# A change to a kernel

A Trainium2 kernel in Tile for eight cores. Each change is traced through the code before it is run; then its result is given, and at the end why.

## The inputs

From the reference program:

~~~python
D_MODEL = 2048
BATCH = 1
SEQ = 512
DEPTH = 1
HEAD_DIM = 128
N_DIFF_HEADS = 8
N_NA_HEADS = 8
DIFF_HALF = HEAD_DIM // 2
DIFF_WIDTH = N_DIFF_HEADS * HEAD_DIM
NA_WIDTH = N_NA_HEADS * HEAD_DIM
MIX_WIDTH = DIFF_WIDTH + NA_WIDTH
IN_COLS = 3 * DIFF_WIDTH + 3 * NA_WIDTH
ROT_DIM = DIFF_HALF // 4
ROPE_THETA = 500000.0
GRID_W = 64
WIN_H = 8
WIN_W = 16
D_FF = 4 * D_MODEL
Q_BLOCK = 128
EPS = 1e-5
NEG_INF = -1e30
kernel_name = "hymba_diffattn_natten_sqrelu_encoder"
_drawn_inputs = setup_float32
def setup_float32(seed: int = 0) -> dict:
    key = jax.random.key(0)
    ks = jax.random.split(key, 16)
    f32 = jnp.float32
    x = jax.random.normal(ks[0], (BATCH, SEQ, D_MODEL), f32)
    norm_mix_g = 1.0 + 0.02 * jax.random.normal(ks[1], (DEPTH, D_MODEL), f32)
    w_in = jax.random.normal(ks[2], (DEPTH, D_MODEL, IN_COLS), f32) * D_MODEL ** -0.5
    lambda_q1 = 0.1 * jax.random.normal(ks[3], (DEPTH, DIFF_HALF), f32)
    lambda_k1 = 0.1 * jax.random.normal(ks[4], (DEPTH, DIFF_HALF), f32)
    lambda_q2 = 0.1 * jax.random.normal(ks[5], (DEPTH, DIFF_HALF), f32)
    lambda_k2 = 0.1 * jax.random.normal(ks[6], (DEPTH, DIFF_HALF), f32)
    diff_subln_g = 1.0 + 0.02 * jax.random.normal(ks[7], (DEPTH, HEAD_DIM), f32)
    na_rel_bias = 0.02 * jax.random.normal(ks[8], (DEPTH, N_NA_HEADS, 2 * WIN_H - 1, 2 * WIN_W - 1), f32)
    w_out = jax.random.normal(ks[9], (DEPTH, MIX_WIDTH, D_MODEL), f32) * MIX_WIDTH ** -0.5
    norm_mlp_g = 1.0 + 0.02 * jax.random.normal(ks[10], (DEPTH, D_MODEL), f32)
    w_up = jax.random.normal(ks[11], (DEPTH, D_MODEL, D_FF), f32) * D_MODEL ** -0.5
    w_down = jax.random.normal(ks[12], (DEPTH, D_FF, D_MODEL), f32) * D_FF ** -0.5
    norm_final_g = 1.0 + 0.02 * jax.random.normal(ks[13], (D_MODEL,), f32)
    return {"x": x, "norm_mix_g": norm_mix_g, "w_in": w_in,
            "lambda_q1": lambda_q1, "lambda_k1": lambda_k1,
            "lambda_q2": lambda_q2, "lambda_k2": lambda_k2,
            "diff_subln_g": diff_subln_g, "na_rel_bias": na_rel_bias,
            "w_out": w_out, "norm_mlp_g": norm_mlp_g, "w_up": w_up,
            "w_down": w_down, "norm_final_g": norm_final_g}
def setup_float32(seed=0):
    import zlib
    import numpy as np
    out = dict(_drawn_inputs(seed))
    spreads = {}
    factors = {'norm_mix_g': 2.732,
     'lambda_q1': 3.842,
     'lambda_k1': 2.79,
     'lambda_q2': 200.0,
     'diff_subln_g': 13.976,
     'na_rel_bias': 37.3,
     'norm_mlp_g': 9.719,
     'norm_final_g': 21.53}
    for name, (base, spread) in spreads.items():
        noise = np.random.default_rng([zlib.crc32(name.encode()), seed]).standard_normal(out[name].shape)
        drawn = base * np.exp(spread * noise) if base else spread * noise
        out[name] = __import__('jax').numpy.asarray(drawn.astype(out[name].dtype))
    for name, factor in factors.items():
        out[name] = (out[name] * factor).astype(out[name].dtype)
    return out
def setup_inputs():
    return {k: jnp.asarray(v).astype(jnp.bfloat16) for k, v in setup_float32(0).items()}
~~~

## The kernel

This version passes the check below. Lines that stand in the diff are not repeated here, as marked.

~~~python
import contextlib
import ml_dtypes
import numpy as np
from concourse import bass, mybir
BF = mybir.dt.bfloat16
F32 = mybir.dt.float32
ACT = mybir.ActivationFunctionType
ALU = mybir.AluOpType
AX = mybir.AxisListType
GROUP = [list(range(8))]
EPS = 1e-5
S, D = 512, 2048
NK = D // 128
MASKED = -1e30
CORES = ("core_a", "core_b", "hbm")
def input_shard_spec():
    return {
# ... lines 18 to 24 stand in the diff
def _tables():
    tok = np.arange(S)
    pos = (tok % 8) * 64 + tok // 8
    inv = 500000.0 ** (-np.arange(0, 16, 2, dtype=np.float32) / 16)
    ang = pos[:, None].astype(np.float32) * inv[None, :]
    cos = np.ones((128, S), np.float32)
    sin = np.zeros((128, S), np.float32)
    rot = np.zeros((128, 128), np.float32)
    for h in range(2):
        for d in range(16):
            p = 64 * h + d
            cos[p] = np.cos(ang[:, d % 8])
            sin[p] = np.sin(ang[:, d % 8])
            if d < 8:
                rot[p + 8, p] = -1.0
            else:
                rot[p - 8, p] = 1.0
    masks = []
    for base in (0, 16, 48):
        c = base + np.arange(128) // 8
        kc = base - 16 + np.arange(48)
        lo = np.clip(c - 8, 0, 48)
        inside = (kc[None, :] >= lo[:, None]) & (kc[None, :] < lo[:, None] + 16)
# ... lines 48 to 54 stand in the diff
def kernel(tc, ins, outs):
    nc = tc.nc
    out = outs[0]
    tab16, tab32 = _tables()
    c16 = nc.inline_tensor(tab16, name="c16")
    c32 = nc.inline_tensor(tab32, name="c32")
# ... lines 61 to 96 stand in the diff
            nc.sync.dma_start(out=xr[:, t, :], in_=_rows(x, t)[:, :, bass.ds(pid * 256, 256)])
        wu = []
        wuv = ins["w_up"].rearrange("o (kt p) c -> p (o kt) c", p=128)
        for q in range(4):
# ... lines 101 to 328 stand in the diff
                gather(cc, gx[h], x2g[h][:])
# ... lines 330 to 389 stand in the diff
~~~

## The check

Each version is built for the chip and then run in the instruction-level simulator with its race detector on. The run must end, and the outputs must be finite and agree with the reference within bounds. A version can fail by a data race, a semaphore race, a deadlock, NaN or inf, wrong values, a read of memory that it has not written, or a refusal by the build. The simulator fills memory that was never written with NaN and refuses most reads of bytes that still belong to an earlier tile. Tile gives a tile its slot at its first write; tiles of one tag take their slots in the order in which the code first writes them, while other ready work may be reordered; a deadlock over slots is found when the kernel is built. The race detector takes semaphore waits and drains, with what follows from them, as order. Queue order serves between TensorE's matmuls and transposes, except in the row-tile case below; on another engine it does not order a compute instruction's write after an earlier compute instruction's read, whatever the distance. It also counts as data races, when nothing orders them, two engines on one PSUM bank and 32-partition quadrant, reads included; two matmuls from different row tiles of one tiling mode into one bank and quadrant; and two Pool instructions in which different Q7 cores both read or both write the same 16 partitions, the cores being counted from each operand's start partition. A wait on an engine's compute instruction covers its earlier compute instructions. Most reads of SBUF or PSUM bytes last written under another tensor's name are refused, padding included.

## Change 1, to the kernel above

~~~diff
--- before.py
+++ after.py
@@ -18,7 +18,7 @@
         "na_rel_bias": (None, CORES, None, None),
         "w_out": (None, None, CORES),
         "w_up": (None, None, CORES),
-        "w_down": (None, CORES, None),
+        "w_down": (None, None, CORES),
         "norm_mlp_g": (None, CORES),
         "norm_final_g": (CORES,),
     }
@@ -48,7 +48,7 @@
         masks.append(np.where(inside, 0.0, MASKED)[::-1])
     ident = np.eye(128, dtype=np.float32)
     ones = np.ones((128, 128), np.float32)
-    half = np.concatenate([ident, rot, ones, cos, sin] + masks + [ident[::-1]], axis=1)
+    half = np.concatenate([ident, rot, ones, ident[::-1]] + masks + [cos, sin], axis=1)
     return half.astype(ml_dtypes.bfloat16), np.concatenate([ident, ones], axis=1)
 def _rows(ap2d, tile):
     return ap2d.rearrange("(r t c) d -> t c r d", r=8, t=4)[tile]
@@ -61,36 +61,58 @@
     pid = nc.sync.partition_id()
     x = ins["x"][0]
     w_in = ins["w_in"].rearrange("o (kt p) (s c) -> p (o kt) s c", p=128, s=6)
-    scratch = nc.dram_tensor("rel_bias_pad", [1, 512], BF)
+    E = mybir.EngineType
     with (
         tc.sbuf_pool(name="const", bufs=1) as cp,
         tc.sbuf_pool(name="wts", bufs=1) as wp,
         tc.sbuf_pool(name="work", bufs=1) as kp,
-        tc.sbuf_pool(name="comm", bufs=1) as mp,
         tc.psum_pool(name="ps", bufs=8) as pp,
+        tc.manual_schedule(engines={E.PE, E.Activation, E.DVE}),
     ):
         def bank(shape, dtype=F32):
             return pp.tile(shape, dtype, name="bank", tag="bank")
-        gd = mp.tile([128, 8, S], BF, name="gd")
-        gn = [mp.tile([128, 8, S // 2], BF, name=f"gn{h}") for h in range(2)]
-        gx = [mp.tile([128, 8, 2, S // 2], BF, name=f"gx{h}") for h in range(2)]
-        gs = mp.tile([128, 8, 4], F32, name="gs")
-        shared = [gd, *gn, *gx, gs]
+        def s4(shape, dtype, name):
+            return wp.tile(shape, dtype, name=name, tag="s4", bufs=10)
+        def g8(shape, dtype, name):
+            return wp.tile(shape, dtype, name=name, tag="g8", bufs=8)
+        def mm(o, a, b, start, stop):
+            nc.tensor.matmul(o, lhsT=a, rhs=b, start=start, stop=stop)
+        sem = {}
+        @contextlib.contextmanager
+        def opened(tiles, n=None):
+            with tc.collective(replica_groups=GROUP, shared_outs=[t[:] for t in tiles], sems=n or len(tiles)) as cc:
+                sem.update({id(t): s for t, s in zip(tiles, cc.sems)})
+                yield cc
+        def gather(cc, dst, src_ap, s=None):
+            s = s or sem[id(dst)]
+            ap = dst if isinstance(dst, bass.AP) else dst[:]
+            inc = cc.remote_dma_broadcast_einops(
+                ap, src_ap, remote_sem=s,
+                repeat="R p f -> S p R f" if len(ap.shape) == 3 else "R p m f -> S p R m f")
+            cc.wait_inc(s, inc, acquire=[ap])
+        ident = cp.tile([128, 128], BF, name="ident")
+        nc.sync.dma_start(out=ident[:], in_=c16[:, 0:128])
+        grow = cp.tile([16, 128], BF, name="grow")
+        nc.scalar.dma_start(out=grow[:], in_=ins["norm_mix_g"].rearrange("o (kt p) -> (o kt) p", p=128))
         xs = []
         for t in range(4):
-            xt = wp.tile([128, D], BF, name=f"x{t}", tag="s4", bufs=10)
+            xt = s4([128, D], BF, f"x{t}")
             nc.sync.dma_start(out=xt[:], in_=_rows(x, t))
             xs.append(xt)
+        t32 = cp.tile([128, 256], F32, name="t32")
+        nc.scalar.dma_start(out=t32[:], in_=c32[:, :])
+        t16 = cp.tile([128, tab16.shape[1] - 128], BF, name="t16")
+        nc.scalar.dma_start(out=t16[:], in_=c16[:, 128:])
         win = []
         for s in range(6):
-            w = wp.tile([128, NK, 128], BF, name=f"win{s}", tag="s4", bufs=10)
+            w = s4([128, NK, 128], BF, f"win{s}")
             for h in range(2):
                 nc.sync.dma_start(
                     out=w[:, h * 8 : h * 8 + 8, :],
                     in_=w_in[:, h * 8 : h * 8 + 8, s, bass.ds(pid * 128, 128)],
                 )
             win.append(w)
-        wo = wp.tile([128, NK, 256], BF, name="wo")
+        wo = g8([128, NK, 256], BF, "wo")
         nc.sync.dma_start(out=wo[:], in_=ins["w_out"].rearrange("o (kt p) c -> p (o kt) c", p=128))
         xr = wp.tile([128, 4, 256], BF, name="xr")
         for t in range(4):
@@ -101,228 +123,294 @@
             w = wp.tile([128, 4, 1024], BF, name=f"wu{q}", tag="s8", bufs=4)
             nc.sync.dma_start(out=w[:], in_=wuv[:, q * 4 : q * 4 + 4, :])
             wu.append(w)
-        wd = []
-        for k in range(8):
-            w = wp.tile([128, D], BF, name=f"wd{k}", tag="s4", bufs=10)
-            nc.sync.dma_start(out=w[:], in_=ins["w_down"][0, k * 128 : k * 128 + 128, :])
-            wd.append(w)
-        t16 = cp.tile([128, tab16.shape[1]], BF, name="t16")
-        nc.gpsimd.dma_start(out=t16[:], in_=c16[:, :])
-        t32 = cp.tile([128, 256], F32, name="t32")
-        nc.gpsimd.dma_start(out=t32[:], in_=c32[:, :])
-        ident, rot, ones = t16[:, 0:128], t16[:, 128:256], t16[:, 256:384]
-        cos, sin = t16[:, 384:896], t16[:, 896:1408]
-        mask = [t16[:, 1408 + 48 * i : 1456 + 48 * i] for i in range(3)]
-        flip = t16[:, 1552:1680]
+        rot, ones, flip = t16[:, 0:128], t16[:, 128:256], t16[:, 256:384]
+        mask = [t16[:, 384 + 48 * i : 432 + 48 * i] for i in range(3)]
+        cos, sin = t16[:, 528:1040], t16[:, 1040:1552]
         ident32, ones32 = t32[:, 0:128], t32[:, 128:256]
-        gmix = cp.tile([128, NK], BF, name="gmix")
-        nc.gpsimd.dma_start(out=gmix[:], in_=ins["norm_mix_g"].rearrange("o (kt p) -> p (o kt)", p=128))
-        gmlp = cp.tile([128, 2], BF, name="gmlp")
-        nc.gpsimd.dma_start(out=gmlp[:], in_=ins["norm_mlp_g"].rearrange("o (m p) -> p (o m)", p=128))
-        gsub = cp.tile([128, 1], BF, name="gsub")
-        nc.gpsimd.dma_start(out=gsub[:], in_=ins["diff_subln_g"].rearrange("o p -> p o"))
-        gfin = cp.tile([128, 256], BF, name="gfin")
-        nc.gpsimd.dma_start(out=gfin[:], in_=ins["norm_final_g"][:].partition_broadcast(128))
+        zrow = cp.tile([1, 512], BF, name="zrow")
+        nc.gpsimd.memset(zrow[:], 0.0)
+        nc.gpsimd.dma_start(out=zrow[:, 16 : 16 + 465], in_=ins["na_rel_bias"].rearrange("o h a b -> (o h) (a b)"))
         lams = cp.tile([128, 4, 64], BF, name="lams")
         for i, n in enumerate(("lambda_q1", "lambda_k1", "lambda_q2", "lambda_k2")):
             nc.gpsimd.dma_start(out=lams[:, i, :], in_=ins[n][0].partition_broadcast(128))
-        zrow = cp.tile([1, 512], BF, name="zrow")
-        nc.vector.memset(zrow[:], 0.0)
-        nc.gpsimd.dma_start(out=zrow[:, 16 : 16 + 465], in_=ins["na_rel_bias"].rearrange("o h a b -> (o h) (a b)"))
-        nc.gpsimd.dma_start(out=scratch[:, :], in_=zrow[:])
+        gsub = cp.tile([128, 1], BF, name="gsub")
+        nc.gpsimd.dma_start(out=gsub[:], in_=ins["diff_subln_g"].rearrange("o p -> p o"))
         braw = cp.tile([128, 8, 48], BF, name="braw")
+        za = zrow[:]
         for j in range(8):
-            src = bass.AP(scratch[:, :].tensor, 16 + j * 31 - 16, [[1, 16], [31, 8], [1, 48]])
+            src = bass.AP(za.tensor, za.offset + 16 + j * 31 - 16, [list(za.ap[0]), [1, 16], [31, 8], [1, 48]])
             nc.gpsimd.dma_start(out=braw[:, j, :], in_=src)
-        bias = []
-        for i in range(3):
-            b = cp.tile([128, 8, 48], BF, name=f"bias{i}")
-            nc.vector.tensor_tensor(b[:], braw[:], mask[i].unsqueeze(1).broadcast_to([128, 8, 48]), op=ALU.add)
-            bias.append(b)
+        gmlp = cp.tile([128, 2], BF, name="gmlp")
+        nc.gpsimd.dma_start(out=gmlp[:], in_=ins["norm_mlp_g"].rearrange("o (m p) -> p (o m)", p=128))
+        gfin = cp.tile([128, 256], BF, name="gfin")
+        nc.gpsimd.dma_start(out=gfin[:], in_=ins["norm_final_g"][:].partition_broadcast(128))
         epsc = cp.tile([128, 1], F32, name="epsc")
         nc.vector.memset(epsc[:], EPS)
-        gsub8 = cp.tile([128, 1], F32, name="gsub8")
-        nc.vector.tensor_scalar(gsub8[:], gsub[:], 0.8, None, ALU.mult)
-        gmix32 = cp.tile([128, NK], F32, name="gmix32")
-        nc.vector.tensor_copy(gmix32[:], gmix[:])
-        gmlp32 = cp.tile([128, 2], F32, name="gmlp32")
-        nc.vector.tensor_copy(gmlp32[:], gmlp[:])
-        lprod = cp.tile([128, 2, 64], F32, name="lprod")
-        nc.vector.tensor_tensor(lprod[:], lams[:, 0::2, :], lams[:, 1::2, :], op=ALU.mult)
-        ldot = cp.tile([128, 2], F32, name="ldot")
-        nc.vector.tensor_reduce(ldot[:], lprod[:], AX.X, ALU.add)
-        lexp = cp.tile([128, 2], F32, name="lexp")
-        nc.scalar.activation(lexp[:], ldot[:], ACT.Exp)
-        lam = cp.tile([128, 1], F32, name="lam")
-        nc.vector.scalar_tensor_tensor(lam[:], lexp[:, 0:1], 0.2, lexp[:, 1:2], ALU.add, ALU.subtract)
-        def gather(cc, dst, src_ap):
-                inc = cc.remote_dma_broadcast_einops(
-                    dst[:], src_ap, remote_sem=sem[id(dst)],
-                    repeat="R p f -> S p R f" if len(dst.shape) == 3 else "R p m f -> S p R m f")
-                cc.wait_inc(sem[id(dst)], inc, acquire=[dst[:]])
-        def scatter(cc, dst, src_ap):
-                inc = cc.remote_dma_broadcast_einops(
-                    dst[:], src_ap, remote_sem=sem[id(dst)], rearrange="R p S f -> S p R f")
-                cc.wait_inc(sem[id(dst)], inc, acquire=[dst[:]])
-        sem = {}
-        @contextlib.contextmanager
-        def opened(tiles):
-            with tc.collective(replica_groups=GROUP, shared_outs=[t[:] for t in tiles], sems=len(tiles)) as cc:
-                sem.update({id(t): s for t, s in zip(tiles, cc.sems)})
-                yield cc
-        with opened(shared) as cc:
-            xTs = [kp.tile([128, 4, S], BF, name=f"xT{q}", tag="x4", bufs=4) for q in range(4)]
+        gd = g8([128, 8, S], BF, "gd")
+        gn = g8([128, 8, S], BF, "gn")
+        gx = [wp.tile([128, 8, 2, S // 2], BF, name=f"gx{h}") for h in range(2)]
+        gs = wp.tile([128, 8, 4], F32, name="gs")
+        with opened([gd, gn, *gx, gs], 6) as cc:
+            sem_n = [sem[id(gn)], cc.sems[5]]
+            xTs = [g8([128, 8, S], BF, f"xT{q}") for q in range(2)]
             def xT(k):
-                return xTs[k // 4][:, k % 4, :]
+                return xTs[k // 8][:, k % 8, :]
+            psg = bank([128, NK], BF)
+            nc.tensor.transpose(psg[:], grow[:], ident[0:16, 0:16])
+            gmix32 = cp.tile([128, NK], F32, name="gmix32")
+            nc.vector.tensor_copy(gmix32[:], psg[:])
             xps = [bank([128, 2, S], BF) for _ in range(8)]
-            junk = kp.tile([128, D], BF, name="junk", tag="b4", bufs=4)
-            ss = kp.tile([128, 4], F32, name="ss")
+            ss = kp.tile([128, 5], F32, name="ss")
+            def sq_act(t, c0, c1, col):
+                junk = g8([128, D], BF, "junk")
+                nc.scalar.activation(junk[:, c0:c1], xs[t][:, c0:c1], ACT.Square, accum_out=ss[:, col : col + 1])
+            def sq_dve(t, c0, c1, col):
+                junk = g8([128, D], BF, "junk")
+                nc.vector.scalar_tensor_tensor(junk[:, c0:c1], xs[t][:, c0:c1], 1.0, xs[t][:, c0:c1], ALU.mult, ALU.mult, accum_out=ss[:, col : col + 1])
             for t in range(4):
                 for k in range(NK):
-                    nc.tensor.transpose(xps[k // 2][:, k % 2, t * 128 : t * 128 + 128], xs[t][:, k * 128 : k * 128 + 128], ident)
-                if t % 2 == 0:
-                    nc.scalar.activation(junk[:], xs[t][:], ACT.Square, accum_out=ss[:, t : t + 1])
+                    nc.tensor.transpose(xps[k // 2][:, k % 2, t * 128 : t * 128 + 128], xs[t][:, k * 128 : k * 128 + 128], ident[:])
+                if t == 3:
+                    sq_act(3, 0, D // 2, 3)
+                    sq_dve(3, D // 2, D, 4)
+                elif t % 2 == 0:
+                    sq_act(t, 0, D, t)
                 else:
-                    junk2 = kp.tile([128, D], BF, name="junk2", tag="b4", bufs=4)
-                    nc.vector.scalar_tensor_tensor(junk2[:], xs[t][:], 1.0, xs[t][:], ALU.mult, ALU.mult, accum_out=ss[:, t : t + 1])
+                    sq_dve(t, 0, D, t)
             for k in range(NK):
                 if k % 2 == 0:
                     nc.scalar.activation(xT(k), xps[k // 2][:, k % 2, :], ACT.Copy, scale=gmix32[:, k : k + 1])
                 else:
                     nc.vector.tensor_scalar(xT(k), xps[k // 2][:, k % 2, :], gmix32[:, k : k + 1], None, ALU.mult)
+            nc.vector.tensor_tensor(ss[:, 3:4], ss[:, 3:4], ss[:, 4:5], op=ALU.add)
             lnv = kp.tile([128, 4], F32, name="lnv")
-            nc.scalar.activation(lnv[:], ss[:], ACT.Ln, bias=epsc[:], scale=1.0 / D)
+            nc.scalar.activation(lnv[:], ss[:, 0:4], ACT.Ln, bias=epsc[:], scale=1.0 / D)
             rstd = kp.tile([128, 4], F32, name="rstd")
             nc.scalar.activation(rstd[:], lnv[:], ACT.Exp, scale=-0.5)
-            def project(s):
-                ps = bank([128, S])
+            def project(s, ps, ks):
+                for k in ks:
+                    mm(ps[:], win[s][:, k, :], xT(k), k == 0, k == NK - 1)
+            def values(s, ps, t):
                 for k in range(NK):
-                    nc.tensor.matmul(ps[:], lhsT=win[s][:, k, :], rhs=xT(k), start=k == 0, stop=k == NK - 1)
-                return ps
-            def values(s, name):
-                ps = bank([128, 4, 128])
-                for t in range(4):
-                    for k in range(NK):
-                        nc.tensor.matmul(ps[:, t, :], lhsT=xT(k)[:, t * 128 : t * 128 + 128], rhs=win[s][:, k, :], start=k == 0, stop=k == NK - 1)
+                    mm(ps[:, t, :], xT(k)[:, t * 128 : t * 128 + 128], win[s][:, k, :], k == 0, k == NK - 1)
+            def values_out(ps, name):
                 v = kp.tile([128, 4, 128], BF, name=name)
                 nc.vector.tensor_tensor(v[:], ps[:], rstd[:].unsqueeze(2).broadcast_to([128, 4, 128]), op=ALU.mult)
                 return v
-            psq = project(0)
+            ps_dq = bank([128, S])
+            project(0, ps_dq, range(NK))
+            rawq = kp.tile([128, S], BF, name="rawq")
+            nc.scalar.activation(rawq[:], ps_dq[:], ACT.Copy, scale=0.125)
+            diag = kp.tile([128, 4, 128], F32, name="diag", tag="c2")
+            for t in range(4):
+                nc.vector.tensor_scalar(diag[:, t, :], ident32, rstd[:, t : t + 1], None, ALU.mult)
+            ps_dk = bank([128, S])
+            project(1, ps_dk, range(NK))
             psd = bank([128, S])
-            diag = kp.tile([128, 4, 128], F32, name="diag", tag="c2", bufs=1)
-            for t in range(4):
-                nc.vector.tensor_scalar(diag[:, t, :], ident32, rstd[:, t : t + 1], None, ALU.mult)
-                nc.tensor.matmul(psd[:, t * 128 : t * 128 + 128], lhsT=ones32, rhs=diag[:, t, :], start=True, stop=True)
+            for t in range(4):
+                mm(psd[:, t * 128 : t * 128 + 128], ones32, diag[:, t, :], True, True)
             rstdB = kp.tile([128, S], F32, name="rstdB")
             nc.scalar.copy(rstdB[:], psd[:])
+            rawk = kp.tile([128, S], BF, name="rawk")
+            nc.scalar.copy(rawk[:], ps_dk[:])
             cosr = kp.tile([128, S], F32, name="cosr")
             nc.vector.tensor_tensor(cosr[:], cos, rstdB[:], op=ALU.mult)
             sinr = kp.tile([128, S], F32, name="sinr")
             nc.vector.tensor_tensor(sinr[:], sin, rstdB[:], op=ALU.mult)
-            def rotary(ps, scale, name):
-                raw = kp.tile([128, S], BF, name="raw", tag="raw", bufs=1)
-                nc.scalar.activation(raw[:], ps[:], ACT.Copy, scale=scale)
+            def rotary(ps, raw, scale, name):
                 psr = bank([128, S])
-                nc.tensor.matmul(psr[:], lhsT=rot, rhs=raw[:], start=True, stop=True)
-                t1 = kp.tile([128, S], BF, name="t1", tag="t1", bufs=1)
+                mm(psr[:], rot, raw[:], True, True)
+                t1 = kp.tile([128, S], BF, name="t1", bufs=2)
                 nc.vector.scalar_tensor_tensor(t1[:], ps[:], scale, cosr[:], ALU.mult, ALU.mult)
-                t2 = kp.tile([128, S], BF, name="t2", tag="t2", bufs=1)
+                t2 = kp.tile([128, S], BF, name="t2", bufs=2)
                 nc.vector.tensor_tensor(t2[:], psr[:], sinr[:], op=ALU.mult)
                 o = kp.tile([128, S], BF, name=name)
                 nc.vector.tensor_tensor(o[:], t1[:], t2[:], op=ALU.add)
                 return o
-            dq = rotary(psq, 0.125, "dq")
-            psk = project(1)
-            dk = rotary(psk, 1.0, "dk")
-            dv = values(2, "dv")
-            AT = kp.tile([128, 4, S], BF, name="AT", tag="b4", bufs=4)
-            psO = bank([128, S])
-            for i in range(4):
+            ps_dv = bank([128, 4, 128])
+            values(2, ps_dv, 0)
+            dq = rotary(ps_dq, rawq, 0.125, "dq")
+            dk = rotary(ps_dk, rawk, 1.0, "dk")
+            for t in range(1, 4):
+                values(2, ps_dv, t)
+            dv = values_out(ps_dv, "dv")
+            lprod = cp.tile([128, 2, 64], F32, name="lprod")
+            nc.vector.tensor_tensor(lprod[:], lams[:, 0::2, :], lams[:, 1::2, :], op=ALU.mult)
+            ldot = cp.tile([128, 2], F32, name="ldot")
+            nc.vector.tensor_reduce(ldot[:], lprod[:], AX.X, ALU.add)
+            lexp = cp.tile([128, 2], F32, name="lexp")
+            nc.scalar.activation(lexp[:], ldot[:], ACT.Exp)
+            AT = g8([128, 4, S], BF, "AT")
+            dst = {}
+            def d_scores(i):
                 qs = slice(i * 128, i * 128 + 128)
-                P, st = [], kp.tile([128, 6], F32, name="st", bufs=2)
+                st = kp.tile([128, 6], F32, name="st", bufs=4)
                 pss = [bank([128, S]) for _ in range(2)]
+                P = [kp.tile([128, S], BF, name=f"p{h}", bufs=2) for h in range(2)]
                 for h in range(2):
                     hs = slice(64 * h, 64 * h + 64)
-                    nc.tensor.matmul(pss[h][:], lhsT=dq[hs, qs], rhs=dk[hs, :], start=True, stop=True)
+                    mm(pss[h][:], dq[hs, qs], dk[hs, :], True, True)
                 for h in range(2):
                     nc.vector.tensor_reduce(st[:, h : h + 1], pss[h][:], AX.X, ALU.max, negate=True)
-                    p = kp.tile([128, S], BF, name=f"p{h}", bufs=2)
-                    nc.scalar.activation(p[:], pss[h][:], ACT.Exp, bias=st[:, h : h + 1], accum_out=st[:, 2 + h : 3 + h])
-                    P.append(p)
+                    nc.scalar.activation(P[h][:], pss[h][:], ACT.Exp, bias=st[:, h : h + 1], accum_out=st[:, 2 + h : 3 + h])
+                dst[i] = st, P
+            def d_combine(i):
+                st, P = dst[i]
                 nc.vector.reciprocal(st[:, 4:6], st[:, 2:4])
                 nc.vector.tensor_scalar(P[1][:], P[1][:], st[:, 5:6], lam[:], ALU.mult, ALU.mult)
                 a = kp.tile([128, S], BF, name="a", bufs=2)
                 nc.vector.scalar_tensor_tensor(a[:], P[0][:], st[:, 4:5], P[1][:], ALU.mult, ALU.subtract)
+                dst[i] = a
+            def d_turn(i):
+                a = dst[i]
                 psT = bank([128, 4, 128], BF)
                 for k in range(4):
-                    nc.tensor.transpose(psT[:, k, :], a[:, k * 128 : k * 128 + 128], ident)
-                nc.scalar.copy(AT[:, :, qs], psT[:])
+                    nc.tensor.transpose(psT[:, k, :], a[:, k * 128 : k * 128 + 128], ident[:])
+                nc.scalar.copy(AT[:, :, i * 128 : i * 128 + 128], psT[:])
+            def d_values(i):
+                qs = slice(i * 128, i * 128 + 128)
                 for k in range(4):
-                    nc.tensor.matmul(psO[:, qs], lhsT=dv[:, k, :], rhs=AT[:, k, qs], start=k == 0, stop=k == 3)
+                    mm(psO[:, qs], dv[:, k, :], AT[:, k, qs], k == 0, k == 3)
+            d_scores(0)
+            lam = cp.tile([128, 1], F32, name="lam")
+            nc.vector.scalar_tensor_tensor(lam[:], lexp[:, 0:1], 0.2, lexp[:, 1:2], ALU.add, ALU.subtract)
+            gsub8 = cp.tile([128, 1], F32, name="gsub8")
+            nc.vector.tensor_scalar(gsub8[:], gsub[:], 0.8, None, ALU.mult)
+            gmlp32 = cp.tile([128, 2], F32, name="gmlp32")
+            nc.vector.tensor_copy(gmlp32[:], gmlp[:])
+            ps_nq = bank([128, S])
+            project(3, ps_nq, range(8))
+            d_scores(1)
+            project(3, ps_nq, range(8, NK))
+            d_combine(0)
+            nq = kp.tile([128, S], BF, name="nq")
+            nc.vector.scalar_tensor_tensor(nq[:], ps_nq[:], 128 ** -0.5, rstdB[:], ALU.mult, ALU.mult)
+            d_turn(0)
+            ps_nk = bank([128, S])
+            project(4, ps_nk, range(4))
+            d_scores(2)
+            psO = bank([128, S])
+            d_combine(1)
+            d_values(0)
+            project(4, ps_nk, range(4, 12))
+            d_turn(1)
+            d_scores(3)
+            d_combine(2)
+            project(4, ps_nk, range(12, NK))
+            d_values(1)
+            nk = kp.tile([128, S], BF, name="nk")
+            nc.vector.tensor_tensor(nk[:], ps_nk[:], rstdB[:], op=ALU.mult)
+            d_turn(2)
+            ps_nv = bank([128, 4, 128])
+            values(5, ps_nv, 0)
+            d_values(2)
+            d_combine(3)
+            bias = []
+            for i in range(3):
+                b = cp.tile([128, 8, 48], BF, name=f"bias{i}")
+                nc.gpsimd.tensor_tensor(b[:], braw[:], mask[i].unsqueeze(1).broadcast_to([128, 8, 48]), op=ALU.add)
+                bias.append(b)
+            nst = {}
+            def n_span(i):
+                chunks = [k for k in (i - 1, i, i + 1) if 0 <= k < 4]
+                return chunks, 128 * len(chunks)
+            def n_scores(i):
+                chunks, nkey = n_span(i)
+                k0 = chunks[0] * 128
+                u0 = 16 if i == 0 else 0
+                bm = bias[(0, 1, 1, 2)[i]]
+                ps = bank([128, S])
+                mm(ps[:, :nkey], nq[:, i * 128 : i * 128 + 128], nk[:, k0 : k0 + nkey], True, False)
+                mm(ps[:, :nkey], flip, bm[:, :, u0 : u0 + nkey // 8].rearrange("p j u -> p u j"), False, True)
+                st = kp.tile([128, 3], F32, name="stn", bufs=4)
+                nc.vector.tensor_reduce(st[:, 0:1], ps[:, :nkey], AX.X, ALU.max, negate=True)
+                p = kp.tile([128, 384], BF, name="pn", bufs=4)
+                nc.scalar.activation(p[:, :nkey], ps[:, :nkey], ACT.Exp, bias=st[:, 0:1], accum_out=st[:, 1:2])
+                nst[i] = st, p
+            def n_norm(i):
+                _, nkey = n_span(i)
+                st, p = nst[i]
+                nc.vector.reciprocal(st[:, 2:3], st[:, 1:2])
+                nc.vector.tensor_scalar(p[:, :nkey], p[:, :nkey], st[:, 2:3], None, ALU.mult)
+            def n_turn(i):
+                chunks, nkey = n_span(i)
+                st, p = nst[i]
+                psT = bank([128, 4, 128], BF)
+                for n in range(len(chunks)):
+                    nc.tensor.transpose(psT[:, n, :], p[:, n * 128 : n * 128 + 128], ident[:])
+                pT = kp.tile([128, 3, 128], BF, name="pT", bufs=2)
+                if i % 2:
+                    nc.scalar.copy(pT[:, : len(chunks), :], psT[:, : len(chunks), :])
+                else:
+                    nc.vector.tensor_copy(pT[:, : len(chunks), :], psT[:, : len(chunks), :])
+                nst[i] = pT
+            def n_values(i):
+                chunks, _ = n_span(i)
+                pT = nst[i]
+                if i % 2 == 0:
+                    nst["ps"] = bank([128, 2, 128])
+                psN = nst["ps"]
+                for n, k in enumerate(chunks):
+                    mm(psN[:, i % 2, :], nv[:, k, :], pT[:, n, :], n == 0, n == len(chunks) - 1)
+                if i % 2:
+                    h = i // 2
+                    nc.scalar.copy(mixn[:, h * 256 : h * 256 + 256], psN[:].rearrange("p a b -> p (a b)"))
+                    gather(cc, gn[:, :, h * 256 : h * 256 + 256], mixn[:, h * 256 : h * 256 + 256], sem_n[h])
+            mixn = kp.tile([128, S], BF, name="mixn")
+            n_scores(0)
+            d_turn(3)
+            values(5, ps_nv, 1)
+            n_scores(1)
+            n_norm(0)
+            d_values(3)
             sq = kp.tile([128, S], BF, name="sq")
             nc.scalar.square(sq[:], psO[:])
+            values(5, ps_nv, 2)
             psn = bank([128, S])
-            nc.tensor.matmul(psn[:], lhsT=ones, rhs=sq[:], start=True, stop=True)
-            lr = kp.tile([128, S], F32, name="lr", tag="d2", bufs=1)
+            mm(psn[:], ones, sq[:], True, True)
+            lr = kp.tile([128, S], F32, name="lr", tag="d2")
             nc.scalar.activation(lr[:], psn[:], ACT.Ln, bias=epsc[:], scale=1.0 / 128)
-            rr = kp.tile([128, S], F32, name="rr", tag="e2", bufs=1)
+            rr = kp.tile([128, S], F32, name="rr", tag="e2")
             nc.scalar.activation(rr[:], lr[:], ACT.Exp, scale=-0.5)
             mixd = kp.tile([128, S], BF, name="mixd")
             nc.vector.scalar_tensor_tensor(mixd[:], psO[:], gsub8[:], rr[:], ALU.mult, ALU.mult)
             gather(cc, gd, mixd[:])
-            psq = project(3)
-            nq = kp.tile([128, S], BF, name="nq")
-            nc.vector.scalar_tensor_tensor(nq[:], psq[:], 128 ** -0.5, rstdB[:], ALU.mult, ALU.mult)
-            psk = project(4)
-            nk = kp.tile([128, S], BF, name="nk")
-            nc.vector.tensor_tensor(nk[:], psk[:], rstdB[:], op=ALU.mult)
-            nv = values(5, "nv")
-            psN = bank([128, S])
-            mixn = kp.tile([128, S], BF, name="mixn")
-            for i in range(4):
-                qs = slice(i * 128, i * 128 + 128)
-                chunks = [k for k in (i - 1, i, i + 1) if 0 <= k < 4]
-                nkey = 128 * len(chunks)
-                k0 = chunks[0] * 128
-                u0 = 16 if i == 0 else 0
-                bm = bias[(0, 1, 1, 2)[i]]
-                ps = bank([128, S])
-                nc.tensor.matmul(ps[:, :nkey], lhsT=nq[:, qs], rhs=nk[:, k0 : k0 + nkey], start=True, stop=False)
-                nc.tensor.matmul(ps[:, :nkey], lhsT=flip, rhs=bm[:, :, u0 : u0 + nkey // 8].rearrange("p j u -> p u j"), start=False, stop=True)
-                st = kp.tile([128, 3], F32, name="stn", bufs=2)
-                nc.vector.tensor_reduce(st[:, 0:1], ps[:, :nkey], AX.X, ALU.max, negate=True)
-                p = kp.tile([128, 384], BF, name="pn", bufs=2)
-                nc.scalar.activation(p[:, :nkey], ps[:, :nkey], ACT.Exp, bias=st[:, 0:1], accum_out=st[:, 1:2])
-                nc.vector.reciprocal(st[:, 2:3], st[:, 1:2])
-                nc.vector.tensor_scalar(p[:, :nkey], p[:, :nkey], st[:, 2:3], None, ALU.mult)
-                psT = bank([128, 4, 128], BF)
-                for n in range(len(chunks)):
-                    nc.tensor.transpose(psT[:, n, :], p[:, n * 128 : n * 128 + 128], ident)
-                pT = kp.tile([128, 3, 128], BF, name="pT", bufs=2)
-                nc.scalar.copy(pT[:, : len(chunks), :], psT[:, : len(chunks), :])
-                for n, k in enumerate(chunks):
-                    nc.tensor.matmul(psN[:, qs], lhsT=nv[:, k, :], rhs=pT[:, n, :], start=n == 0, stop=n == len(chunks) - 1)
-                nc.scalar.copy(mixn[:, qs], psN[:, qs])
-                if i % 2:
-                    gather(cc, gn[i // 2], mixn[:, (i - 1) * 128 : (i + 1) * 128])
+            n_norm(1)
+            n_scores(2)
+            n_norm(2)
+            values(5, ps_nv, 3)
+            nv = values_out(ps_nv, "nv")
+            n_turn(0)
+            n_turn(1)
+            n_scores(3)
+            n_norm(3)
+            n_values(0)
+            n_values(1)
+            n_turn(2)
+            n_turn(3)
+            n_values(2)
+            n_values(3)
             psx = [[bank([128, S // 2]) for _ in range(2)] for _ in range(2)]
+            for h in range(2):
+                for m in range(2):
+                    ms = slice(m * 128, m * 128 + 128)
+                    for t in range(2):
+                        mm(psx[h][m][:, t * 128 : t * 128 + 128], xr[:, 2 * h + t, ms], ident[:], t == 0, False)
             for h in range(2):
                 hs = slice(h * 256, h * 256 + 256)
                 for m in range(2):
                     ms = slice(m * 128, m * 128 + 128)
                     for r in range(8):
-                        nc.tensor.matmul(psx[h][m][:], lhsT=wo[:, r, ms], rhs=gd[:, r, hs], start=r == 0, stop=False)
-                    for t in range(2):
-                        nc.tensor.matmul(psx[h][m][:, t * 128 : t * 128 + 128], lhsT=xr[:, 2 * h + t, ms], rhs=ident, start=False, stop=False)
-            x2T = kp.tile([128, 2, S], BF, name="x2T", tag="c2", bufs=1)
+                        mm(psx[h][m][:], wo[:, r, ms], gd[:, r, hs], False, False)
+            x2T = kp.tile([128, 2, S], BF, name="x2T", tag="c2")
             x2g = [kp.tile([128, 2, S // 2], BF, name=f"x2g{h}") for h in range(2)]
-            sq2 = kp.tile([128, 2, S], BF, name="sq2", tag="d2", bufs=1)
+            sq2 = kp.tile([128, 2, S], BF, name="sq2", tag="d2")
             for h in range(2):
                 hs = slice(h * 256, h * 256 + 256)
                 for m in range(2):
                     ms = slice(m * 128, m * 128 + 128)
                     for r in range(8):
-                        nc.tensor.matmul(psx[h][m][:], lhsT=wo[:, 8 + r, ms], rhs=gn[h][:, r, :], start=False, stop=r == 7)
+                        mm(psx[h][m][:], wo[:, 8 + r, ms], gn[:, r, hs], False, r == 7)
                     nc.vector.tensor_scalar(x2g[h][:, m, :], psx[h][m][:], gmlp32[:, m : m + 1], None, ALU.mult)
                     nc.scalar.copy(x2T[:, m, hs], psx[h][m][:])
                     nc.scalar.square(sq2[:, m, hs], psx[h][m][:])
@@ -330,60 +418,66 @@
             pst = bank([128, S])
             for t in range(4):
                 for m in range(2):
-                    nc.tensor.matmul(pst[:, t : t + 1], lhsT=sq2[:, m, t * 128 : t * 128 + 128], rhs=ones[:, 0:1], start=m == 0, stop=m == 1)
+                    mm(pst[:, t : t + 1], sq2[:, m, t * 128 : t * 128 + 128], ones[:, 0:1], m == 0, m == 1)
             part = kp.tile([128, 4], F32, name="part")
             nc.vector.tensor_copy(part[:], pst[:, 0:4])
             gather(cc, gs, part[:])
-            x2n = kp.tile([128, 4, 256], BF, name="x2n", tag="e2", bufs=1)
+            x2n = kp.tile([128, 4, 256], BF, name="x2n", tag="e2")
             psT = bank([128, 4, 256], BF)
             for t in range(4):
                 for m in range(2):
-                    nc.tensor.transpose(psT[:, t, m * 128 : m * 128 + 128], x2T[:, m, t * 128 : t * 128 + 128], ident)
+                    nc.tensor.transpose(psT[:, t, m * 128 : m * 128 + 128], x2T[:, m, t * 128 : t * 128 + 128], ident[:])
             nc.vector.tensor_copy(x2n[:], psT[:])
-            s2 = kp.tile([128, 4], F32, name="s2")
-            nc.vector.tensor_reduce(s2[:], gs[:].rearrange("p r t -> p t r"), AX.X, ALU.add)
-            nc.vector.tensor_scalar(s2[:], s2[:], 1.0 / D, EPS, ALU.mult, ALU.add)
-            r2 = kp.tile([128, 4], F32, name="r2")
-            nc.vector.reciprocal(r2[:], s2[:])
-            aT = kp.tile([128, 8, S], BF, name="aT")
+        wd = []
+        wdv = ins["w_down"][0].rearrange("(r m p) c -> m p r c", r=8, m=8)
+        for m in range(8):
+            w = s4([128, 8, 256], BF, f"wd{m}")
+            ld = nc.sync.dma_start(out=w[:], in_=wdv[m])
+            tc.add_manual_dep(ld.ins, cc.last_trigger.ins.name, mybir.DependencyInfo(mybir.DependencyClass.Sync, mybir.DependencyReason.DATA), reason="after the gathers")
+            wd.append(w)
+        ga = [[g8([128, 8, 2, S // 2], BF, f"ga{h}{q}") for q in range(4)] for h in range(2)]
+        with opened(ga[0] + ga[1]) as ca:
             for h in range(2):
-                hs = slice(h * 256, h * 256 + 256)
+                for q in range(4):
+                    a = kp.tile([128, 2, S // 2], BF, name="aq", bufs=2)
+                    for m2 in range(2):
+                        m = 2 * q + m2
+                        ps = bank([128, S // 2])
+                        for k in range(NK):
+                            mm(ps[:], wu[k // 4][:, k % 4, m * 128 : m * 128 + 128], gx[h][:, k // 2, k % 2, :], k == 0, k == NK - 1)
+                        u = kp.tile([128, S // 2], BF, name="u", bufs=3)
+                        nc.scalar.activation(u[:], ps[:], ACT.Relu)
+                        nc.vector.tensor_tensor(a[:, m2, :], u[:], u[:], op=ALU.mult)
+                    gather(ca, ga[h][q], a[:])
+                if h == 0:
+                    s2 = kp.tile([128, 4], F32, name="s2")
+                    nc.vector.tensor_reduce(s2[:], gs[:].rearrange("p r t -> p t r"), AX.X, ALU.add)
+                    nc.vector.tensor_scalar(s2[:], s2[:], 1.0 / D, EPS, ALU.mult, ALU.add)
+                    r2 = kp.tile([128, 4], F32, name="r2")
+                    nc.vector.reciprocal(r2[:], s2[:])
+        fg = [wp.tile([128, 8, 129], F32, name=f"fg{t}", tag="s8", bufs=4) for t in range(4)]
+        with opened(fg) as cf:
+            def finish(t):
+                fst = kp.tile([128, 2], F32, name="fst", bufs=2)
+                nc.vector.tensor_reduce(fst[:, 0:1], fg[t][:, :, 128:129].rearrange("p r o -> p (r o)"), AX.X, ALU.add)
+                nc.scalar.activation(fst[:, 1:2], fst[:, 0:1], ACT.Ln, bias=epsc[:], scale=1.0 / D)
+                nc.scalar.activation(fst[:, 0:1], fst[:, 1:2], ACT.Exp, scale=-0.5)
+                o = s4([128, 8, 256], BF, "o")
+                nc.vector.tensor_scalar(o[:], fg[t][:, :, 0:128].bitcast(BF), fst[:, 0:1], None, ALU.mult)
+                nc.sync.dma_start(out=_rows(out[0], t), in_=o[:].rearrange("p r c -> p (r c)"))
+            for t in range(4):
+                ts = slice((t % 2) * 128, (t % 2) * 128 + 128)
+                ps = bank([128, 256])
                 for m in range(8):
-                    ps = bank([128, S // 2])
-                    for k in range(NK):
-                        nc.tensor.matmul(ps[:], lhsT=wu[k // 4][:, k % 4, m * 128 : m * 128 + 128], rhs=gx[h][:, k // 2, k % 2, :], start=k == 0, stop=k == NK - 1)
-                    u = kp.tile([128, S // 2], BF, name="u", bufs=3)
-                    nc.scalar.activation(u[:], ps[:], ACT.Relu)
-                    nc.vector.tensor_tensor(aT[:, m, hs], u[:], u[:], op=ALU.mult)
-        rv = [kp.tile([128, 8, 256], BF, name=f"rv{t}", tag="x4", bufs=4) for t in range(4)]
-        fg = [wp.tile([128, 8, 129], F32, name=f"fg{t}", tag="s8", bufs=4) for t in range(4)]
-        with opened(rv + fg) as cb:
-            cf = cb
-            for t in range(4):
-                ts = slice(t * 128, t * 128 + 128)
-                y = kp.tile([128, 8, 256], BF, name="y", tag="b4", bufs=4)
-                for j in range(4):
-                    ps = bank([128, 8, 64])
-                    for k in range(8):
-                        nc.tensor.matmul(ps[:], lhsT=aT[:, k, ts], rhs=wd[k][:].rearrange("p (d s) -> p d s", d=8)[:, :, j * 64 : j * 64 + 64], start=k == 0, stop=k == 7)
-                    if j % 2:
-                        nc.vector.tensor_copy(y[:, :, j * 64 : j * 64 + 64], ps[:])
-                    else:
-                        nc.scalar.copy(y[:, :, j * 64 : j * 64 + 64], ps[:])
-                scatter(cb, rv[t], y[:])
-                red = kp.tile([128, 256], F32, name="red", bufs=2)
-                nc.vector.tensor_reduce(red[:], rv[t][:].rearrange("p r c -> p c r"), AX.X, ALU.add)
+                    for r in range(8):
+                        mm(ps[:], ga[t // 2][m // 2][:, r, m % 2, ts], wd[m][:, r, :], m == 0 and r == 0, m == 7 and r == 7)
                 x3 = kp.tile([128, 256], F32, name="x3", bufs=2)
-                nc.vector.scalar_tensor_tensor(x3[:], red[:], r2[:, t : t + 1], x2n[:, t, :], ALU.mult, ALU.add)
+                nc.vector.scalar_tensor_tensor(x3[:], ps[:], r2[:, t : t + 1], x2n[:, t, :], ALU.mult, ALU.add)
                 fs = kp.tile([128, 129], F32, name="fs", bufs=2)
                 junk3 = kp.tile([128, 256], BF, name="junk3", bufs=2)
                 nc.scalar.activation(junk3[:], x3[:], ACT.Square, accum_out=fs[:, 128:129])
                 nc.vector.tensor_tensor(fs[:, 0:128].bitcast(BF), x3[:], gfin[:], op=ALU.mult)
                 gather(cf, fg[t], fs[:])
-                fst = kp.tile([128, 2], F32, name="fst", bufs=2)
-                nc.vector.tensor_reduce(fst[:, 0:1], fg[t][:, :, 128:129].rearrange("p r o -> p (r o)"), AX.X, ALU.add)
-                nc.scalar.activation(fst[:, 1:2], fst[:, 0:1], ACT.Ln, bias=epsc[:], scale=1.0 / D)
-                nc.scalar.activation(fst[:, 0:1], fst[:, 1:2], ACT.Exp, scale=-0.5)
-                o = kp.tile([128, 8, 256], BF, name="o", tag="b4", bufs=4)
-                nc.vector.tensor_scalar(o[:], fg[t][:, :, 0:128].bitcast(BF), fst[:, 0:1], None, ALU.mult)
-                nc.sync.dma_start(out=_rows(out[0], t), in_=o[:].rearrange("p r c -> p (r c)"))
+                if t:
+                    finish(t - 1)
+            finish(3)
~~~

### Trace

1. The diff in order.
- `input_shard_spec`: `w_down` is now sharded on its last axis.
- `_tables`: the columns of `half` are reordered.
- Prologue: the DRAM scratch goes; `manual_schedule` over PE, Activation and DVE comes in; pool `comm` goes; tag `g8` (8 slots) takes `wo`, `gd`, `gn`, `xT`, `junk`, `AT` and `ga`; `gn` becomes one tile with two semaphores.
- Loads: `ident` and `t16` are split, `grow` replaces `gmix`, `braw` is read from SBUF `zrow`, `wd` moves later, and `bias` goes to Pool.
- Attention: the two head groups are interleaved; `rawq`, `rawk` and deeper `t1`, `t2`, `pn`, `st`, `stn` appear.
- `psx`: the residual matmuls come first.
- MLP: activations are gathered into `ga`, and `rv`, `red`, `aT` and `y` go.
- Tail: `finish(t - 1)` trails by one trip.

2. Table columns. `t16` skips 128 columns: `rot` 0:128, `ones` 128:256, `flip` 256:384, three masks of 48 up to 528, `cos` 528:1040, `sin` 1040:1552. The array has 128·4 + 144 + 1024 = 1680 columns, and 1680 − 128 = 1552. It agrees.

3. Can the `braw` read leave `zrow` or meet NaN? `nc.gpsimd.memset(zrow[:], 0.0)` writes all 512 elements, and the bias DMA then covers 16:481. For j = 7 the start is 217 and the largest index is 217 + 15 + 7·31 + 47 = 496. Dim 0 names one partition; later dims step within its row, as the Trainium skill (SBUF) requires. It closes in bounds. The Pool `tensor_tensor` has SBUF operands only, all starting at partition 0.

4. Can the PSUM order deadlock over eight banks? `psg` takes one and the eight `xps` need its slot back for the last, which the `gmix32` copy gives, earlier in DVE order. The xT copies free `xps`. Later peaks: `ps_dq`, `ps_dk`, `ps_dv` and two `psr` make 5; `psO`, `ps_nk`, two `pss` and a `psT` make 5; four `psx` with `pst` and `psT` make 6. Every reader that frees a bank precedes the write needing it, so no cycle appears.

5. Does the residual-first `psx` lose data? `mm(psx[h][m][:, t * 128 : t * 128 + 128], xr[:, 2 * h + t, ms], ident[:], t == 0, False)`: t = 0 clears the bank's bits and writes columns 0:128. t = 1 finds clear bits and overwrites 128:256. The `gd` and `gn` matmuls then add everywhere. This is the bit behaviour the Trainium skill (PSUM) gives. `d_values(i)` and `values(..., t)` each finish a column group before the next start in that bank, so a cleared bit harms nothing.

6. Do the ring depths hold? `p0`/`p1` have two slots: scores 0 and 1 fill them, `d_combine(0)` precedes scores 2, and `d_combine(1)` precedes scores 3. `a` is turned before its third use. `pT` 0 and 1 are consumed by `n_values` before `n_turn(2)`. `pn` has four slots for four uses. No cycle.

7. Tag slots. In `g8`: `wo`, `gd`, `gn` and five `junk` make 8; the junks have no readers and free at once, then come `xT0`, `xT1` and `AT`. All are dead before the eight `ga` need slots: the `psx` matmuls are the last readers of `wo`, `gd` and `gn`. In `s4`: four `xs` and six `win` make 10; `wd0`–`wd7` reuse eight; the first two `o` have slots, and later ones follow earlier output DMAs or the last `wd` reads. It closes.

8. Gathers. `opened([gd, gn, *gx, gs], 6)` gives six semaphores for five tiles, and `sem_n` pairs `gn`'s own with `cc.sems[5]`, so each half has its own count.

9. MLP values. `wdv` row r·1024 + m·128 + p matches core r's chunk m. `ga[t // 2][m // 2][:, r, m % 2, ts]` is [128, 128] and `wd[m][:, r, :]` is [128, 256], giving one [128, 256] bank over 64 matmuls. `r2` still scales the sum and `x2n` adds the residual. The values agree.

10. Does SBUF hold all this? `g8` grew the weights pool, so bytes per partition are due. Pool `wts`: `s4` 10·4096 = 40960, `g8` 8·8192 = 65536, `xr` 2048, `s8` 32768, `gx` 16384, `gs` 128: total 157824.

11. Pool `const`, padded to 32 bytes: `ident` and `grow` 512, `t32` 1024, `t16` 3104, `zrow` 1024, `lams` 512, `braw` 768, `gfin` 512, `lprod` 512, `bias` 2304, `gmix32` 64, eight small tiles 256: total 10592.

12. Pool `work`: `dv`, `nv`, `rawq`, `rawk`, `dq`, `dk`, `nq`, `nk`, `mixn`, `sq`, `mixd` 11264; `c2`, `d2`, `e2` 6144; `rstdB`, `cosr`, `sinr` 6144; `t1`, `t2` 4096; `p0`, `p1` 4096; `a` 2048; `pn` 3072; `pT` 1536; `x2g` 2048; `aq` 2048; `u` 1536; `x3` 2048; `fs` 1088; `junk3` 1024; `st`, `stn` 256; other small tiles 256. Total 48704.

13. The sum is 157824 + 10592 + 48704 = 217120 bytes. The Trainium skill (SBUF) gives 224 KiB less a 16 KiB descriptor scratch, about 208 KiB = 212992 bytes. The excess is 4128.

14. Cross-check on the passing version: `const` 10368, `wts` 83968, `comm` 32896, `work` 84928, together 212160, under 212992 by 832. The difference agrees by parts: weights and comm +40960, const +224, work −36224 (minus `x4`, `b4`, `aT` and `red`, 43008; plus 6784 in new buffers), net +4960. The old version had less than 1 KiB left; the growth exceeds it. Pools all stay open together in one `with`, and distinct names without a shared tag hold distinct slots, since `dq` and `dk` live at once with `bufs=1`.

15. Weighing: values, bank order, slot order and semaphores all close. The space total alone fails, on every schedule and before any run. The doubt left is the exact usable size, which is stated as approximate. The forecast is that the build refuses the kernel for lack of SBUF.

Verdict before the run: the build refuses it (chance of passing: 34 in 100).

### Result

The version was refused by the build.

~~~text
ValueError: Not enough space for pool "work" with 47.5625 kb per partition, max_allocated=0 in MemoryType.SB. There was 43.375 kb per partition left
Pool allocated at kernel.py:80
~~~

## Trying a fix

Steps 10 to 13 found this. The message's 47.5625 kb for "work" is step 12's 48704 bytes; 43.375 kb left is 44416. A repair must save 4288 bytes. Dead attention buffers `p0`, `p1` and `a` can serve `aq`, `x3` and `junk3`, keeping every depth.

~~~diff
--- before.py
+++ after.py
@@ -247,5 +247,5 @@
                 st = kp.tile([128, 6], F32, name="st", bufs=4)
                 pss = [bank([128, S]) for _ in range(2)]
-                P = [kp.tile([128, S], BF, name=f"p{h}", bufs=2) for h in range(2)]
+                P = [kp.tile([128, S], BF, name=f"p{h}", tag=f"p{h}", bufs=2) for h in range(2)]
                 for h in range(2):
                     hs = slice(64 * h, 64 * h + 64)
@@ -259,5 +259,5 @@
                 nc.vector.reciprocal(st[:, 4:6], st[:, 2:4])
                 nc.vector.tensor_scalar(P[1][:], P[1][:], st[:, 5:6], lam[:], ALU.mult, ALU.mult)
-                a = kp.tile([128, S], BF, name="a", bufs=2)
+                a = kp.tile([128, S], BF, name="a", tag="a", bufs=2)
                 nc.vector.scalar_tensor_tensor(a[:], P[0][:], st[:, 4:5], P[1][:], ALU.mult, ALU.subtract)
                 dst[i] = a
@@ -440,5 +440,5 @@
             for h in range(2):
                 for q in range(4):
-                    a = kp.tile([128, 2, S // 2], BF, name="aq", bufs=2)
+                    a = kp.tile([128, 2, S // 2], BF, name="aq", tag="p0", bufs=2)
                     for m2 in range(2):
                         m = 2 * q + m2
@@ -472,8 +472,8 @@
                     for r in range(8):
                         mm(ps[:], ga[t // 2][m // 2][:, r, m % 2, ts], wd[m][:, r, :], m == 0 and r == 0, m == 7 and r == 7)
-                x3 = kp.tile([128, 256], F32, name="x3", bufs=2)
+                x3 = kp.tile([128, 256], F32, name="x3", tag="p1", bufs=2)
                 nc.vector.scalar_tensor_tensor(x3[:], ps[:], r2[:, t : t + 1], x2n[:, t, :], ALU.mult, ALU.add)
                 fs = kp.tile([128, 129], F32, name="fs", bufs=2)
-                junk3 = kp.tile([128, 256], BF, name="junk3", bufs=2)
+                junk3 = kp.tile([128, 256], BF, name="junk3", tag="a", bufs=2)
                 nc.scalar.activation(junk3[:], x3[:], ACT.Square, accum_out=fs[:, 128:129])
                 nc.vector.tensor_tensor(fs[:, 0:128].bitcast(BF), x3[:], gfin[:], op=ALU.mult)
~~~

The three shared tags save 2048 + 2048 + 1024 = 5120 bytes, so `work` needs 43584 of 44416. The last readers, `d_combine(3)` and `d_turn(3)`, stand before every new writer, so the added waits make no cycle. Slot sizes match or exceed. The risk left is a fault in the wide rewrite that allocation hid, such as in the gathers or slots of `g8`; the other trace steps found none. Chance of passing: 77 in 100.

The patched version was refused by the build.

~~~text
ValueError: Unable to balance aps with more than 3 dims for APs braw_169 and zrow_159 with shapes [128, 1, 1, 48] and [1, 16, 8, 48]; aps [[384, 128], [1, 1], [1, 1], [1, 48]] and [[512, 1], [1, 16], [31, 8], [1, 48]]
Generated at kernel.py:142
ant_traceback:   File "test.py", line 546, in test_kernel
_ret = kernel(tc, ins, outs)
File "kernel.py", line 142, in kernel
nc.gpsimd.dma_start(out=braw[:, j, :], in_=src)
I-170:  PL DMACopy wait:S[DMASW1_88]>=16 out=[sym_ap(braw_169)] in=[sym_ap(zrow_159)] queue=qPoolDynamic mode=Copy oob_is_err=True cce_op=AluOpType.bypass single_packet=False ant_dge_precooked=False  update:S[DMASW6_88]+=16 layer=timed_kernel
~~~

### A second try, on top of the first

The space refusal is gone, and a second fault that it hid now shows. The message names the eight `braw` copies. Reading SBUF `zrow` puts `list(za.ap[0])`, one partition, before the dims [1, 16], [31, 8], [1, 48]: four dims, printed as [1, 16, 8, 48]. The destination puts its 128 rows in dim 0, so the build must balance [128, 1, 1, 48] against it and cannot above 3 dims. Step 3 checked only bounds. The `za` source lines set it off. A repair has to supply a source of at most three dims. The DRAM copy `scratch` has no partition dim, and its three-dim read built in the passing version, so only these lines return; cutting the copies by partition would need 128 of them. The other printed DMAs show no such source.

~~~diff
--- before.py
+++ after.py
@@ -62,4 +62,5 @@
     x = ins["x"][0]
     w_in = ins["w_in"].rearrange("o (kt p) (s c) -> p (o kt) s c", p=128, s=6)
+    scratch = nc.dram_tensor("rel_bias_pad", [1, 512], BF)
     E = mybir.EngineType
     with (
@@ -137,7 +138,7 @@
         nc.gpsimd.dma_start(out=gsub[:], in_=ins["diff_subln_g"].rearrange("o p -> p o"))
         braw = cp.tile([128, 8, 48], BF, name="braw")
-        za = zrow[:]
+        nc.gpsimd.dma_start(out=scratch[:, :], in_=zrow[:])
         for j in range(8):
-            src = bass.AP(za.tensor, za.offset + 16 + j * 31 - 16, [list(za.ap[0]), [1, 16], [31, 8], [1, 48]])
+            src = bass.AP(scratch[:, :].tensor, 16 + j * 31 - 16, [[1, 16], [31, 8], [1, 48]])
             nc.gpsimd.dma_start(out=braw[:, j, :], in_=src)
         gmlp = cp.tile([128, 2], BF, name="gmlp")
~~~

The source is again [16, 8, 48] against [128, 48], a form that built and ran. All 512 elements of `scratch` are written first, the largest index read is 496, and Tile orders the reads after the write. No SBUF total changes. The semaphore numbers in the message suggest that scheduling was already done. The doubt left lies in later building, races or values of the gathers and `ga` matmuls, which no run has reached. Chance of passing: 80 in 100.

The patched version passed the check.

The run confirms both repairs in the simulator; the patched version was not run on a chip. They cure the faults. Given up are the direct SBUF read of `zrow` and private slots for `aq`, `x3` and `junk3`. "The message names the eight `braw` copies": it names one, I-170. "Step 3 checked only bounds": also NaN. "would need 128": fixing the dim of 8 gives 64 copies, untried.

## Why change 1 failed

Two build rules decide the case. By the first message, a pool must fit in what the earlier ones leave; the three SBUF pools share one `with`, so their reservations add up. Before the change the kernel stood at 212160 bytes by the count of step 14, and it fitted. Shared tags cure this because the attention tiles are dead before the MLP and the tail write theirs.

By the second message, a DMA whose two access patterns differ in shape must be balanced, and with more than three dims this one could not be. An SBUF source spends its first dim on the partition, so the three-dim window over the bias row becomes four. Before the change the window was read from the DRAM tensor `scratch`, which has no partition dim: [16, 8, 48] against 128 rows of 48. The bounds of the window are the same in both forms and decide nothing. The patched version reads from `scratch` again and keeps the rest of the change.

On a chip. The build refuses this version, so no program exists and nothing reaches a chip.

The trace in hindsight. The forecast was right. Step 12's 48704 bytes is exactly the message's 47.5625 KiB. Step 13's "The excess is 4128" is false: 48704 − 44416 = 4288, because the message implies 157824 + 10592 + 44416 = 212832 usable bytes, 160 below the 212992 taken from an approximate figure. Step 14's "under 212992 by 832" becomes 672 under 212832; the growth of 4960 exceeds either. Step 15's "The space total alone fails" is false as well: the `braw` copy of step 3, in bounds as that step says, was refused for its dims once the space fitted. The patched version's pass supports the bank, ring, slot and gather reasoning of steps 4 to 9 in the simulator; its shared tags leave the depths that step 6 counts.

To carry over. When a change moves buffers into a shared ring or adds named tiles while the SBUF pools are nearly full, add every pool in bytes per partition, counting each tag as bufs times its largest tile, padded to 32 bytes. Treat about 208 KiB as approximate: the message here implies 160 bytes less. When a DMA's source moves from DRAM to SBUF, count its dims again with the partition dim, besides its bounds.
